# A change to a kernel

A Trainium2 kernel in raw Bass. Each change is traced through the code before it is run; then its result is given, and at the end why.

## The inputs

From the reference program:

~~~python
D_MODEL = 1024
BATCH = 1
SEQ = 256
DEPTH = 1
PLE_DIM = 256
MIX_WIDTH = D_MODEL
HG_WIDTH = D_MODEL // 2
HG_HEADS = 4
HG_DK = HG_WIDTH // HG_HEADS
HG_DV = HG_WIDTH // HG_HEADS
HG_CHUNK = 64
SB_WIDTH = MIX_WIDTH - HG_WIDTH
SB_HEADS = 8
SB_DH = SB_WIDTH // SB_HEADS
SB_BLOCK = 128
D_FF = -(-8 * D_MODEL // (3 * 256)) * 256
IN_COLS = 4 * HG_WIDTH + 3 * SB_WIDTH
EPS = 1e-6
D_MIX = D_MODEL
D_LRU = D_MIX // 2
LRU_HEADS = 8
LRU_HEAD_DIM = D_LRU // LRU_HEADS
CONV_WIDTH = 4
LRU_C = 8.0
D_GLA = D_MIX - D_LRU
GLA_HEADS = 4
GLA_DV = D_GLA // GLA_HEADS
GLA_DK = GLA_DV // 2
GLA_GATE_RANK = 16
GLA_GATE_NORM = 16.0
GLA_CHUNK = 64
N_GROUPS = 4
EXPERTS_PER_GROUP = 8
N_EXPERTS = N_GROUPS * EXPERTS_PER_GROUP
TOP_K = 2
D_EXPERT = D_MODEL // 2
MOE_BLOCK = 256
D_IN_PROJ = 2 * D_LRU + 2 * GLA_HEADS * GLA_DK + 2 * D_GLA + GLA_GATE_RANK
_drawn_inputs = setup_inputs
def setup_inputs(seed=0):
    out = dict(first_inputs(seed))
    for name, value in second_inputs(seed + 1).items():
        if name != "x":
            out[name + "_2"] = value
    return out
def setup_inputs(seed=0):
    import zlib
    import numpy as np
    out = dict(_drawn_inputs(seed))
    spreads = {}
    factors = {'conv_b_2': 3.393,
     'lru_br_2': 23.312,
     'lru_bi_2': 7.56,
     'gla_ba_2': 8.0,
     'b_coarse_2': 28.581,
     'b_fine_2': 8.0}
    for name, (base, spread) in spreads.items():
        noise = np.random.default_rng([zlib.crc32(name.encode()), seed]).standard_normal(out[name].shape)
        drawn = base * np.exp(spread * noise) if base else spread * noise
        out[name] = __import__('jax').numpy.asarray(drawn.astype(out[name].dtype))
    for name, factor in factors.items():
        out[name] = (out[name] * factor).astype(out[name].dtype)
    return out
~~~

## The kernel

This version passes the check below. Parts that the changes do not touch are left out, as marked.

~~~python
from contextlib import ExitStack
import concourse.bass as bass
from concourse import mybir
F32 = mybir.dt.float32
F32R = mybir.dt.float32r
I32 = mybir.dt.int32
U32 = mybir.dt.uint32
ALU = mybir.AluOpType
ACT = mybir.ActivationFunctionType
AX = mybir.AxisListType
P = 128
EPS = 1e-6
# ... lines 13 to 15 left out
def build_program(nc, d, out):
    T, D = d["x"].shape[1:]
    KT = D // P
    TT = T // P
    D_FF = d["w_down"].shape[1]
# ... lines 21 to 43 left out
    NO = -(-NE // NBUF) * NBUF
    CH = 2048
    assert (T, D, DE, NE) == (256, 1024, 512, 32) and HW == 512
    ctx = ExitStack()
    with ctx:
# ... lines 49 to 85 left out
        for engine, steps in (
                ("act_a", (("gain_ready", 1), ("x_hi", 8), ("hT_ready", 4), ("vec_ready", 2), ("pT_ready", 1), ("lb_ready", 2),
                           ("csig_ready", 1), ("hg_sig", 4), ("vtok_ready", 4),
                           ("half_kept", 2 * (levels - 1)), ("a_ready", 8),
                           ("pp_out", 4))),
                ("act_b", (("lam", 3), ("glr_out", 1), ("gv_out", 2), ("ga", 5), ("ge_ready", 4),
# ... lines 92 to 119 left out
        def sem(name):
            name, _ = shared.get(name, (name, 0))
            if name not in sems:
                sems[name] = ctx.enter_context(nc.semaphore(name))
            return sems[name]
# ... lines 125 to 130 left out
        slot = [Wlo[:, i * CH:(i + 1) * CH] for i in range(6)]
# ... lines 132 to 134 left out
        projR = sb("projR", [P, (IN1 // P) * T])
# ... lines 136 to 155 left out
        ones = sb("ones", [P, T])
# ... lines 157 to 184 left out
        bank = [ctx.enter_context(nc.psum_tensor(f"bank{i}", [P, 512], F32)) for i in range(4)]
        acc = ctx.enter_context(nc.psum_tensor("acc", [P, 4, 512], F32))
# ... lines 187 to 200 left out
        csil = sb("csil", [P, KT])
        cnow = crep[:, KT * 32:KT * 36]
        def upto(name, value=1):
            _, before = shared.get(name, (name, 0))
            return sem(name), value + before
# ... lines 206 to 215 left out
        HALF = CH // 2
# ... lines 217 to 271 left out
        def act_source(act, name, src, at, ready):
            for b in range(4):
                ready(b)
                act.activation(tile(R24_r[:, at[0]:at[0] + KT * T], 2 * b, 2), tile(src, 2 * b, 2),
                               ACT.Copy).then_inc(sem(f"{name}_src_hi"), 1)
# ... lines 277 to 296 left out
        def pe_dense(pe, layer, ready):
# ... lines 298 to 304 left out
            with pe.Fori(1, n // 2) as i:
# ... lines 306 to 324 left out
        def pe_norm(pe, name, n, squares, out):
            for k in range(n):
                if k % 2 == 0:
                    pe.wait_ge(*upto(f"{name}_sq", k // 2 + 1))
                mm = pe.matmul(out, ones[:, 0:P], tile(squares, k),
# ... lines 330 to 349 left out
        GV = projR[:, 20 * T:20 * T + TT * HW]
        TA, TA1, TA2 = 384, 448, 512
        lsx = SV4
        wrb = projR[:, 24 * T:24 * T + HT * P]
        wib = projR[:, 26 * T:26 * T + HT * P]
# ... lines 355 to 402 left out
        Wx += [[w3_gate[:, :], projR[:, 3072:3072 + WSZ], R24[:, 0:WSZ]]]
        MAXWIN = NE + SLOTS // WIN
# ... lines 405 to 413 left out
        def level_k(li):
            return kd[li % 3] if li else tile(projR, 4, 4)
        def blocks(ap, L):
            return ap.rearrange("p (n l) -> p n l", l=2 * L)
        def mod_row(b):
            return slot[9][:, (b - 1) * 512:b * 512] if b else mixin[:, 0:512]
        block = ctx.enter_context(nc.Block())
        ffn_g = d["w_gate_up"][0].rearrange("(k p) n -> p k n", p=P)
        ffn_d = d["w_down"][0].rearrange("(k p) n -> p k n", p=P)
        NF = D_FF // 256
# ... lines 424 to 432 stand in the diff
        def ada_slot(g):
            return ADA_SLOT[g]
        def ada_round(g):
            return ADA_SLOT[:g + 1].count(ADA_SLOT[g])
        @block.sync
        def _(sp):
# ... lines 439 to 446 stand in the diff
            for j in range(2):
                sp_load(sp, proj1, 0, j)
# ... lines 449 to 451 left out
            for i in range(1, IN1 // 512):
# ... lines 453 to 455 left out
                ada_load(i - 1)
            for j in range(2):
                sp.wait_ge(*upto(f"proj1_lo{j}", IN1 // 512 * 2))
            for g in range(6, ADA_FIRST):
                ada_load(g)
# ... lines 461 to 466 stand in the diff
                sp.dma_start(slot[0].rearrange("p (k n) -> p k n", k=KT),
                             ffn_g[:, :, bass.ds(i * 256, 256)]).then_inc(sem("gate_full"), 16)
                if not first:
                    sp.wait_ge(*upto("up_lo", i))
                sp.dma_start(slot[1].rearrange("p (k n) -> p k n", k=KT),
                             ffn_g[:, :, bass.ds(i * 256 + D_FF, 256)]).then_inc(sem("up_full"), 16)
            def ffn_load_out(i, first):
                if not first:
                    sp.wait_ge(*upto("down_lo", i))
                sp.dma_start(slot[4].rearrange("p (k n) -> p k n", k=2),
                             ffn_d[:, bass.ds(i * 2, 2), :]).then_inc(sem("down_full"), 16)
            ffn_load_in(0, True)
            sp_rest(sp, wout1)
# ... lines 480 to 488 stand in the diff
            sp.wait_ge(*upto("wout1_lo0", 4))
            sp.wait_ge(*upto("wout1_lo1", 4))
            sp_dense(sp, pgate)
            sp.wait_ge(*upto("gate_lo", NF))
            sp.wait_ge(*upto("up_lo", NF))
# ... lines 494 to 503 left out
            sp_first(sp, proj2)
# ... lines 505 to 521 stand in the diff
            sp.dma_start(wv[:, :, NG:NL], d["w_fine_2"][0].rearrange("(k p) n -> p k n", p=P)
                          ).then_inc(sem("rw_in"), 16)
# ... lines 524 to 569 left out
            with sp.Fori(1, NO // NBUF) as i:
# ... lines 571 to 577 left out
        def _(pool):
            pool.memset(ones[:, :], 1.0).then_inc(sem("ones_set"), 1)
# ... lines 580 to 589 left out
                               ).then_inc(sem("ident_set"), 1)
# ... lines 591 to 656 left out
            pool.wait_ge(*upto("mod_ready", ADA_B))
# ... lines 658 to 694 left out
        def _(act):
# ... lines 696 to 706 left out
            act.activation(vec[:, 0:KT], bank[4][:, 0:KT], ACT.Copy).then_inc(sem("gain_ready"), 1)
            act.wait_ge(*upto("gain_ready"))
            for k in range(KT):
                act.wait_ge(*upto("xT_done", k // 2 + 1))
                act.activation(tile(R24_r, k), bank[XT_BANKS[k // 2]][:, (k % 2) * T:(k % 2 + 1) * T],
                               ACT.Copy, scale=v("attn_pre_norm", k)).then_inc(sem("x_hi"), 1)
# ... lines 713 to 723 left out
            act.activation(vec[:, KT:NV], bank[4][:, P + KT:P + NV], ACT.Copy).then_inc(sem("vec_ready"), 1)
# ... lines 725 to 735 left out
            act.activation(pT[:, :], bank[5][:, :], ACT.Copy).then_inc(sem("pT_ready"), 1)
# ... lines 737 to 747 left out
            act.activation(T4[:, :], tile(projR, 4, 4), ACT.Sigmoid).then_inc(sem("hg_sig"), 1)
            act.activation(S4[:, :], tile(projR, 0, 4), ACT.Sigmoid).then_inc(sem("hg_sig"), 1)
# ... lines 750 to 752 left out
            act.activation(G4[:, :], tile(projR, 12, 4), ACT.Sigmoid).then_inc(sem("hg_sig"), 1)
            for n, dst in enumerate((V4, SV4)):
                for t in range(TT):
                    act.wait_ge(*upto("vtok_done", n * TT + t + 1))
                    act.activation(dst[:, t * HW:(t + 1) * HW], bank[2 + t][:, :], ACT.Copy
# ... lines 758 to 763 left out
                    act.activation(lb_[:, part], zb[:, part], ACT.Abs).then_inc(sem("sp"), 1)
# ... lines 765 to 770 left out
                                       ).then_inc(sem("sp"), 1)
# ... lines 772 to 777 left out
                                       ).then_inc(sem("sp"), 1)
# ... lines 779 to 782 left out
            for li in range(len(ALL_LEVELS) - 1):
# ... lines 784 to 791 left out
                act.activation(blocks(level_q(li + 1), L)[:, :, 0:L],
                               blocks(level_q(li), L)[:, :, 0:L], ACT.Copy
                               ).then_inc(sem("half_kept"), 1)
                act.activation(blocks(level_k(li + 1), L)[:, :, L:2 * L],
                               blocks(level_k(li), L)[:, :, L:2 * L], ACT.Copy
# ... lines 797 to 799 left out
            act.wait_ge(*upto("ada_done", KT))
            act.activation(mod_row(0), bank[ADA_BANK[0]][:, :], ACT.Copy).then_inc(sem("ada_row"), 1)
# ... lines 802 to 809 left out
            for b in range(2):
                act.wait_ge(*upto("hg_mul", b + 1))
                act.activation(tile(R24_r, 2 * b, 2), tile(mixin, 2 * b, 2), ACT.Copy
                               ).then_inc(sem("wout1_src_hi"), 1)
            for b in range(2):
                act.wait_ge(*upto("osb_done", b + 1))
                for m in range(2):
                    k = 2 * b + m
                    act.activation(tile(R24_r, HT + k), bank[2 + b][:, m * T:(m + 1) * T], ACT.Copy,
# ... lines 819 to 825 left out
            act.activation(slot_r[6], slot[0], ACT.Copy).then_inc(sem("gate_hi"), 1)
            act.wait_ge(*upto("up_full", 16))
            act.activation(slot_r[8], slot[1], ACT.Copy).then_inc(sem("up_hi"), 1)
# ... lines 829 to 839 left out
            for b in range(4):
                act.wait_ge(*upto("h1_ready", b + 1))
                for k in range(2 * b, 2 * b + 2):
                    act.activation(tile(R24_r[:, SRC_HI[0]:SRC_HI[0] + KT * T], k), tile(hT, k), ACT.Copy,
# ... lines 844 to 846 left out
            def ffn_parts(i, last):
                act.wait_ge(*upto("gate_done", i + 1))
                if not last:
                    act.wait_ge(*upto("gate_full", i * 16 + 32))
                    act.activation(slot_r[6], slot[0], ACT.Copy).then_inc(sem("gate_hi"), 1)
                act.wait_ge(*upto("gate_scaled", i + 1))
                act.activation(S4[:, 0:512], S4[:, 0:512], ACT.Silu).then_inc(sem("silu_ready"), 1)
                act.wait_ge(*upto("down_full", i * 16 + 16))
                act.wait_ge(*upto("down_done", i))
                act.activation(slot_r[10], slot[4], ACT.Copy).then_inc(sem("down_hi"), 1)
                act.wait_ge(*upto("hid_ready", i + 1))
                act.activation(T4_r[:, 0:512], S4[:, 512:1024], ACT.Copy).then_inc(sem("hid_hi"), 1)
                if not last:
                    act.wait_ge(*upto("up_full", i * 16 + 32))
                    act.wait_ge(*upto("up_done", i + 1))
                    act.activation(slot_r[8], slot[1], ACT.Copy).then_inc(sem("up_hi"), 1)
            with act.Fori(0, NF - 1) as i:
                ffn_parts(i, False)
            ffn_parts(NF - 1, True)
# ... lines 866 to 874 left out
            for b in range(4):
                act.wait_ge(*upto("pp_done", b + 1))
                act.activation(tile(xk, 2 * b, 2), bank[PP_BANKS[b]][:, :], ACT.Copy
# ... lines 878 to 903 left out
            for k in range(KT):
                act.wait_ge(*upto("nmix2_out", k + 1))
                act.activation(tile(R24_r[:, SRC_HI[0]:SRC_HI[0] + KT * T], k), tile(uT, k), ACT.Identity,
# ... lines 907 to 912 stand in the diff
            act.wait_ge(*upto("proj2_out0", IN2_FULL // 512))
            act.wait_ge(*upto("proj2_out1", IN2_FULL // 512))
            for t in range(TT):
                act.wait_ge(*upto("gv_done", t + 1))
                act.activation(GV[:, t * HW:(t + 1) * HW], bank[5 + t][:, :], ACT.Copy
                               ).then_inc(sem("gv_out"), 1)
            act.wait_ge(*upto("ga_done"))
            for k in range(GLA_QT):
                act.activation(lsx[:, k * T:(k + 1) * T], bank[4][:, k * T:(k + 1) * T], ACT.Identity,
                               bias=v("gla_ba_2", k)).then_inc(sem("ga"), 1)
            act.wait_ge(*upto("ga", 2))
            act.activation(lsx[:, 512:1024], lsx[:, 0:512], ACT.Abs).then_inc(sem("ga"), 1)
            act.wait_ge(*upto("ga", 3))
            act.activation(lsx[:, 512:1024], lsx[:, 512:1024], ACT.Exp, scale=-1.0
                           ).then_inc(sem("ga"), 1)
            act.wait_ge(*upto("ga", 4))
            act.activation(lsx[:, 512:1024], lsx[:, 512:1024], ACT.Ln, bias=1.0
                           ).then_inc(sem("ga"), 1)
# ... lines 931 to 949 left out
            act.activation(tile(projR, 16, 4), tile(projR, 16, 4), ACT.Silu
                           ).then_inc(sem("gout_ready"), 1)
            for b in range(2):
# ... lines 953 to 955 left out
                act.activation(tile(XC, 2 * b, 2), bank[b][:, :], ACT.Copy).then_inc(sem("og_out"), 1)
# ... lines 957 to 960 left out
            act_first(act, wout2)
            for b in range(2):
# ... lines 963 to 971 stand in the diff
            act_norm(act, "nffn2", hT, KT, D, lambda b: act.wait_ge(*upto("x2_ready", 2 * b + 2)))
            shift("nffn2", 3 * KT)
            act.wait_ge(*upto("lgt_done"))
            act.activation(lgT, bank[0][0:NL, 0:T], ACT.Copy).then_inc(sem("lgt_out"), 1)
# ... lines 976 to 978 left out
            act.activation(gt2band, bank[2][:, 0:256], ACT.Copy).then_inc(sem("gt2_band"), 1)
            act.wait_ge(*upto("tok_done", 4))
            for b in range(4):
                act.activation(h2_hi[:, b * 512:(b + 1) * 512], bank[4 + b][:, :], ACT.Copy
# ... lines 983 to 986 left out
            for n, at in enumerate((12, 13, 7, 8)):
                for t in range(TT):
                    act.activation(slot_diag[n * TT + t], ident[:, :],
                                   ACT.Copy, scale=rs[:, at * TT + t:at * TT + t + 1]
                                   ).then_inc(sem("slot_diag"), 1)
            for k in range(KT):
                act.wait_ge(*upto("xs_done", k + 1))
                act.activation(xs_tile(k), bank[k % 2][:, :], ACT.Copy
                               ).then_inc(sem("xs_out"), 1)
            act.wait_ge(*upto("tbl_ready"))
            def expert(i, par):
                windows = act.value_load(tbl[0:1, bass.ds(i * NBUF + (NW_AT + par), 1)],
                                         min_val=0, max_val=NWIN)
                with act.If(windows > 0):
                    before = act.value_load(tbl[0:1, bass.ds(i * NBUF + (WB_AT + par), 1)],
                                            min_val=0, max_val=MAXWIN)
                    def window(now):
# ... lines 1004 to 1007 left out
                        act.activation(
                            hidT.rearrange("p (c s) -> p c s", c=2),
                            bank[2][:, 0:T].rearrange("p (c s) -> p c s", c=2)
                            [:, :, 2 * WIN:P], ACT.Copy).then_inc(sem("ht_out"), 1)
                        act.wait_ge(*upto("y_scaled", now))
                        act.activation(yp_hi, yb, ACT.Copy).then_inc(sem("yp_hi"), 1)
                    window(before + 1)
                    with act.If(windows > 1):
                        with act.Fori(1, NWIN) as w:
# ... lines 1017 to 1020 left out
            with act.Fori(0, NO // NBUF) as i:
# ... lines 1022 to 1032 left out
        def _(pe):
# ... lines 1034 to 1045 left out
            def ada(g):
                b, k = ADA_GROUPS[g]
                pe.wait_ge(*upto(f"ada_full{ada_slot(g)}", 16 * ada_round(g)))
                for j in range(4):
                    mm = pe.matmul(bank[ADA_BANK[b]][32 * j:32 * j + 32, :], crep[:, k * 32:(k + 1) * 32],
                                   slot[ada_slot(g)][:, j * 512:(j + 1) * 512],
                                   start=(k == 0), stop=(k == KT - 1), skip_group_check=True)
                mm.then_inc(sem("ada_done"), 1)
# ... lines 1054 to 1064 left out
            for k in range(KT):
                if k % 2 == 0:
                    pe.wait_ge(*upto("n1_sq", k // 2 + 1))
                mm = pe.matmul(bank[7][:, 0:T], ones[:, 0:P], tile(mixin, k),
# ... lines 1069 to 1078 left out
            with pe.Fori(1, IN1 // 512) as r:
# ... lines 1080 to 1083 left out
            for g in range(3):
                ada(g)
            pe.wait_ge(*upto("proj1_out0", IN1 // 512))
            pe.wait_ge(*upto("proj1_out1", IN1 // 512))
            for n, first in enumerate((8, 24)):
                for t in range(TT):
                    if n:
                        pe.wait_ge(*upto("vtok_ready", t + 1))
                    for c in range(4):
                        mm = pe.transpose(bank[2 + t][:, c * P:(c + 1) * P],
                                          half(projR, first + c, t), ident[:, :])
                    mm.then_inc(sem("vtok_done"), 1)
            pe.wait_ge(*upto("vtok_ready", 2 * TT))
            for h in range(SB_HEADS):
# ... lines 1098 to 1100 left out
                q, k = tile(projR, 16 + h // 2)[r, :], tile(projR, 20 + h // 2)[r, :]
# ... lines 1102 to 1104 left out
            for g in range(3, 6):
                ada(g)
# ... lines 1107 to 1109 left out
            for h in range(HG_HEADS):
                for t in range(TT):
                    mm = pe.matmul(bank[2 + h // 2][:, (h % 2) * T + t * P:(h % 2) * T + (t + 1) * P],
                                   half(projR, 4 + h, t), half(projR, h, t), start=True, stop=True)
# ... lines 1114 to 1130 left out
            for g in range(6, ADA_FIRST):
                ada(g)
            def mod(b):
                pe.wait_ge(*upto("ada_row", b + 1))
                for c in range(4):
                    mm = pe.transpose(bank[ADA_BANK[b]][:, c * P:(c + 1) * P],
                                      mod_row(b)[:, c * P:(c + 1) * P], ident[:, :])
                mm.then_inc(sem("mod_done"), 1)
# ... lines 1139 to 1150 left out
            mod(0)
# ... lines 1152 to 1204 left out
            def down(i, first, last):
                pe.wait_ge(*upto("down_lo", i + 1))
                pe.wait_ge(*upto("hid_lo", i + 1))
                for k in range(2):
                    x_hi, x_lo = T4_r[:, k * T:(k + 1) * T], T4_r[:, 512 + k * T:512 + (k + 1) * T]
                    for m in range(KT):
                        o = bank[2 + m // 2][:, (m % 2) * T:(m % 2 + 1) * T]
                        c = slice(k * D + m * P, k * D + (m + 1) * P)
                        pe.matmul(o, slot_r[10][:, c], x_hi,
                                  start=(first and k == 0 and m % 2 == 0), stop=False,
                                  skip_group_check=True)
                        pe.matmul(o, slot_r[10][:, c], x_lo, start=False, stop=False,
                                  skip_group_check=True)
                        mm = pe.matmul(o, slot_r[11][:, c], x_hi, start=False,
                                       stop=(last and k == 1), skip_group_check=True)
# ... lines 1220 to 1228 left out
            with pe.Fori(1, NF - 1) as i:
# ... lines 1230 to 1232 left out
            down(NF - 1, False, True)
# ... lines 1234 to 1237 left out
            pe.wait_ge(*upto("hid_ready", NF))
            for b in range(4):
                if PP_BANKS[b] == 2:
                    pe.wait_ge(*upto("nfpost_out", 2))
                for m in range(2):
                    for k in range(PLE // P):
                        mm = pe.matmul(bank[PP_BANKS[b]][:, m * T:(m + 1) * T],
                                       slot[5][:, k * D + (2 * b + m) * P:k * D + (2 * b + m + 1) * P],
                                       tile(pT, k), start=(k == 0), stop=(k == PLE // P - 1))
                mm.then_inc(sem("pp_done"), 1)
# ... lines 1248 to 1254 stand in the diff
                mm = pe.matmul(bank[4][0:GATE_RANK, 0:T], wlr[:, k * GATE_RANK:(k + 1) * GATE_RANK],
                               tile(uT, k), start=(k == 0), stop=(k == KT - 1))
            mm.then_inc(sem("glr_done"), 1)
            pe.wait_ge(*upto("proj2_out0", IN2_FULL // 512))
            pe.wait_ge(*upto("proj2_out1", IN2_FULL // 512))
            for t in range(TT):
                for c in range(4):
                    mm = pe.transpose(bank[5 + t][:, c * P:(c + 1) * P], half(projR, 12 + c, t),
                                      ident[:, :])
                mm.then_inc(sem("gv_done"), 1)
            pe.wait_ge(*upto("glr_out"))
            for k in range(GLA_QT):
# ... lines 1267 to 1275 stand in the diff
                    mm = pe.matmul(bank[b0 + k // 2][:, (k % 2) * T:(k % 2 + 1) * T],
                                   w[:, k * P:(k + 1) * P], tile(XC, k), start=True, stop=True)
                mm.then_inc(sem("lgate_done"), 1)
            for n, L in enumerate((0, 64, P)):
# ... lines 1280 to 1282 left out
                for h in range(GLA_HEADS):
                    r = slice((h % 2) * 64, (h % 2) * 64 + 64)
                    for t in range(TT):
# ... lines 1286 to 1289 left out
                        mm = pe.matmul(bank[6 + h % 2][:, at + t * P:at + (t + 1) * P],
                                       k2[n % 2][r, at + kt * P:at + (kt + 1) * P],
                                       q2[n % 2][r, at + qt * P:at + (qt + 1) * P],
# ... lines 1293 to 1300 stand in the diff
            for h in range(GLA_HEADS):
                o = bank[h // 2][:, (h % 2) * T:(h % 2 + 1) * T]
# ... lines 1303 to 1305 left out
                xat = (h % 2) * T + (h // 2) * P
                pe.matmul(o[:, P:T], v0, SX2[:, xat:xat + P], start=True, stop=False)
# ... lines 1308 to 1316 stand in the diff
                mm = pe.matmul(bank[2 + h // 2][:, (h % 2) * T:(h % 2 + 1) * T], ones[:, 0:P],
# ... lines 1318 to 1327 stand in the diff
            pe.wait_ge(*upto("gt2_diag"))
            for k in range(KT):
                mm = pe.matmul(bank[2][(k // 2) * WIN:(k // 2 + 1) * WIN, (k % 2) * P:(k % 2 + 1) * P],
                               ones[:, 0:WIN], gt2_diag[:, k * P:(k + 1) * P], start=True, stop=True)
# ... lines 1332 to 1337 left out
            pe.matmul(bank[0][0:NL, 0:T], bcf[:, :], ones[0:1, 0:T], start=False, stop=True
# ... lines 1339 to 1351 left out
            pe.matmul(bank[1][0:NE, 3 * NE:3 * NE + 1], A0, ones[:, 0:1], start=True, stop=False)
            pe.matmul(bank[1][0:NE, 3 * NE:3 * NE + 1], A1, ones[:, 0:1], start=False, stop=True)
            pe.matmul(bank[1][:, 0:NE], tri_lt[:, :], A0, start=True, stop=True)
            pe.matmul(bank[1][:, NE:2 * NE], ones[:, 0:P], A0, start=True, stop=False)
            pe.matmul(bank[1][:, NE:2 * NE], tri_lt[:, :], A1, start=False, stop=True)
            pe.matmul(bank[1][:, 2 * NE:3 * NE], ones[:, 0:P], A0, start=True, stop=False)
            pe.matmul(bank[1][:, 2 * NE:3 * NE], ones[:, 0:P], A1, start=False, stop=True
# ... lines 1359 to 1369 left out
            for k in range(KT):
# ... lines 1371 to 1374 left out
                if k == 6:
                    pe.wait_ge(*upto("perm_set", 2))
                    pe.matmul(bank[3][:, 0:NV5 * NO + 1], ones[0:NE, 0:P], permv, start=True, stop=True
# ... lines 1378 to 1390 left out
            for n in range(4 * TT):
                mm = pe.matmul(bank[2 + n // 4][:, (n % 4) * P:(n % 4 + 1) * P], ones[:, 0:P],
# ... lines 1393 to 1405 left out
            def expert(i, par):
# ... lines 1407 to 1409 left out
                with pe.If(windows > 0):
# ... lines 1411 to 1445 left out
                    with pe.If(windows > 1):
                        with pe.Fori(1, NWIN) as w:
# ... lines 1448 to 1451 left out
            with pe.Fori(0, NO // NBUF) as i:
                expert(i, 0)
            total = pe.value_load(tbl[0:1, NV5 * NO:NV5 * NO + 1], min_val=1, max_val=MAXWIN)
            pe.wait_ge(*upto("yp_lo", total))
            combine(True).then_inc(sem("comb_done"), 1)
        @block.vector
        def _(dve):
# ... lines 1459 to 1517 left out
            for h in range(SB_HEADS):
# ... lines 1519 to 1521 left out
                dve.scalar_tensor_tensor(out=zb[:, h * 384:(h + 1) * 384], in0=bank[h % 4][:, 0:384],
                                         scalar=SCALE_SB, in1=bigm[:, :], op0=ALU.mult, op1=ALU.add
# ... lines 1524 to 1560 left out
            dve.tensor_tensor(level_q(0), tile(projR, 0, 4), T4[:, :], ALU.mult
                              ).then_inc(sem("qk_ready"), 1)
            collect(0, 2, DIAG)
            for li in range(len(LEVELS)):
                grow(li)
                collect(li + 1, 2 * (li % 2), li)
                if li == 6:
                    dve.wait_ge(*upto("sp", 6))
                    for n in range(2):
                        c = slice(n * 1536, (n + 1) * 1536)
                        dve.scalar_tensor_tensor(out=lb_[:, c], in0=zb[:, c], scalar=0.0, in1=lb_[:, c],
                                                 op0=ALU.max, op1=ALU.add).then_inc(sem("lm_ready"), 1)
# ... lines 1573 to 1579 left out
            def mod(b):
                dve.wait_ge(*upto("mod_done", b + 1))
                dve.tensor_tensor(
                    modT[:, b * 16:(b + 1) * 16].rearrange("p (j c) -> p j c", c=4),
                    bank[ADA_BANK[b]][:, :].rearrange("p (c j r) -> p j c r", c=4, r=32)[:, :, :, 0],
                    badaT[:, b * 16:(b + 1) * 16].rearrange("p (j c) -> p j c", c=4), ALU.add
                ).then_inc(sem("mod_ready"), 1)
            for h in range(SB_HEADS):
                c = slice(h * 384, (h + 1) * 384)
                dve.wait_ge(*upto("sx_done", h + 1))
                dve.tensor_tensor(zb[:, c], bank[4 + h % 2][:, 0:384], zb[:, c], ALU.add
                                  ).then_inc(sem("sx_ready"), 1)
            mod(0)
# ... lines 1593 to 1598 left out
            for b in range(2):
                dve.wait_ge(*upto("nhg_sq", b + 1))
                dve.tensor_tensor(tile(mixin, 2 * b, 2), bank[b][:, :], tile(projR, 12 + 2 * b, 2),
# ... lines 1602 to 1615 left out
            def lo(raw, hi, dst, name, count):
                dve.wait_ge(*upto(f"{name}_hi", count))
                dve.tensor_tensor(dst, raw, hi.bitcast(F32), ALU.subtract
                                  ).then_inc(sem(f"{name}_lo"), 1)
            def mix_out(c):
# ... lines 1621 to 1631 left out
                dve.tensor_tensor(tile(mixT, 2 * c, 2), tile(mixT, 2 * c, 2), T4[:, 0:512], ALU.add
                                  ).then_inc(sem("mix_out"), 1)
            dve_rinv(dve, "nhg")
            lo(slot[0], slot_r[6], slot_r[7], "gate", 1)
# ... lines 1636 to 1652 left out
            def h1(b):
# ... lines 1654 to 1658 left out
                dve.tensor_tensor(tile(hT, 2 * b, 2), tile(hT, 2 * b, 2), tile(mixT, 2 * b, 2), ALU.add
# ... lines 1660 to 1668 left out
            lo(slot[1], slot_r[8], slot_r[9], "up", 1)
            dve_rinv(dve, "nffn")
# ... lines 1671 to 1683 stand in the diff
                dve.tensor_tensor(S4[:, 512:1024], S4[:, 0:512], bank[1][:, :], ALU.mult
                                  ).then_inc(sem("hid_ready"), 1)
                dve.wait_ge(*upto("hid_ready", i + 1))
                lo(S4[:, 512:1024], T4_r[:, 0:512], T4_r[:, 512:1024], "hid", i + 1)
                if not last:
                    lo(slot[1], slot_r[8], slot_r[9], "up", i + 2)
            def mod_gain(n, name, sc, ready):
                dve.scalar_tensor_tensor(out=gs[:, n * KT:(n + 1) * KT], in0=modT[:, sc:sc + KT],
                                         scalar=1.0, in1=vec[:, VO[name]:VO[name] + KT],
                                         op0=ALU.add, op1=ALU.mult).then_inc(sem(ready), 1)
            dve.wait_ge(*upto("mod_ready"))
# ... lines 1695 to 1699 left out
            dve.tensor_tensor(lru[:, HT:2 * HT], lru[:, HT:2 * HT], lru[:, 0:HT], ALU.subtract
                              ).then_inc(sem("lam_v"), 1)
# ... lines 1702 to 1710 stand in the diff
                for m in range(2):
                    k = 2 * b + m
# ... lines 1713 to 1721 left out
            def h2(b):
# ... lines 1723 to 1725 left out
                dve.tensor_tensor(tile(hT, 2 * b, 2), tile(hT, 2 * b, 2), tile(mixT, 2 * b, 2), ALU.add
# ... lines 1727 to 1733 left out
            def h3(b):
# ... lines 1735 to 1739 left out
                dve.tensor_tensor(tile(hT, 2 * b, 2), tile(hT, 2 * b, 2), tile(mixT, 2 * b, 2), ALU.add
# ... lines 1741 to 1757 left out
            def proj2_source(b):
                for k in range(2 * b, 2 * b + 2):
                    dve.wait_ge(*upto("proj2_src_hi", k + 1))
                    dve.scalar_tensor_tensor(out=tile(src_lo, k), in0=tile(uT, k), scalar=modT[:, k:k + 1],
                                             in1=tile(src_hi, k).bitcast(F32), op0=ALU.add,
# ... lines 1763 to 1768 stand in the diff
                dve.tensor_scalar(tile(XC, k), tile(projR, k), v("conv_w_2", 3 * HT + k),
                                  v("conv_b_2", k), ALU.mult, ALU.add).then_inc(sem("conv"), 1)
            for sh in range(1, 4):
                for k in range(HT):
                    dve.wait_ge(*upto("conv", HT * (sh - 1) + k + 1))
                    dve.scalar_tensor_tensor(
                        out=tile(XC, k)[:, sh:T], in0=tile(projR, k)[:, 0:T - sh],
                        scalar=v("conv_w_2", (3 - sh) * HT + k), in1=tile(XC, k)[:, sh:T],
                        op0=ALU.mult, op1=ALU.add).then_inc(sem("conv"), 1)
            dve.wait_ge(*upto("ga", 5))
# ... lines 1779 to 1783 left out
            for c in range(8):
                dve.tensor_tensor_scan(b64[:, c * 64:(c + 1) * 64], ones[:, 0:64],
                                       ls[:, c * 64:(c + 1) * 64], 0.0, ALU.mult, ALU.add
                                       ).then_inc(sem("b64_ready"), 1)
            for k in range(GLA_QT):
                dve.tensor_tensor_scan(b256[:, k * T:(k + 1) * T], ones[:, 0:T],
                                       ls[:, k * T:(k + 1) * T], 0.0, ALU.mult, ALU.add
# ... lines 1791 to 1793 left out
            gq, gk = tile(projR, 8, 2), tile(projR, 10, 2)
# ... lines 1795 to 1844 left out
            y = tile(projR, 4, 4)
# ... lines 1846 to 1848 left out
            dve.tensor_scalar(gel, gel, GELU_CUBIC, 1.0, ALU.mult, ALU.add
# ... lines 1850 to 1856 left out
            dve.scalar_tensor_tensor(out=th, in0=T4[:, :], scalar=1.0, in1=th, op0=ALU.add,
                                     op1=ALU.mult).then_inc(sem("lru_m"), 1)
            dve.wait_ge(*upto("gelu_tanh"))
            dve.scalar_tensor_tensor(out=gel, in0=gel, scalar=1.0, in1=y, op0=ALU.add, op1=ALU.mult
# ... lines 1861 to 1865 left out
            for k in range(HT):
                dve.tensor_tensor_scan(tile(T4, k), tile(A8, k), tile(G4, k), 0.0, ALU.mult, ALU.add
# ... lines 1868 to 1884 left out
            for b in range(2):
                dve.wait_ge(*upto("og_normed", b + 1))
                c = slice(b * 512, (b + 1) * 512)
# ... lines 1888 to 1896 stand in the diff
            dve.wait_ge(*upto("wout2_out1", 2))
            for k in range(KT):
                dve.scalar_tensor_tensor(out=tile(hT, k), in0=tile(mixT2, k),
                                         scalar=modT[:, 2 * KT + k:2 * KT + k + 1], in1=tile(hT, k),
                                         op0=ALU.mult, op1=ALU.add).then_inc(sem("x2_ready"), 1)
# ... lines 1902 to 1904 left out
            def step(ins):
                ins.then_inc(sem("route"), 1)
# ... lines 1907 to 1925 left out
            def first_of(eq, iota, dst, n, i):
                step(dve.scalar_tensor_tensor(out=eq, in0=eq, scalar=-1000.0, in1=iota,
                                              op0=ALU.mult, op1=ALU.add))
# ... lines 1929 to 1932 left out
            step(dve.tensor_reduce(val(2), tab(0, NG), AX.X, ALU.add))
            step(dve.reciprocal(val(2), val(2)))
            step(dve.tensor_scalar(tab(128, NG), tab(128, NG), -NEG_BIG, NEG_BIG, ALU.mult, ALU.add))
            grp = rt[:, 128:128 + TT * NG].unsqueeze(2).to_broadcast([P, TT * NG, EPG])
            step(dve.tensor_copy(rt[:, 192:192 + TT * NE].rearrange("p (g e) -> p g e", e=EPG), grp))
            step(dve.tensor_tensor(tab(192), tab(192), lgv[:, :, NG:NL], ALU.add))
# ... lines 1939 to 1941 left out
            step(dve.scalar_tensor_tensor(out=tab(192), in0=tab(TA1), scalar=2 * NEG_BIG,
                                          in1=tab(192), op0=ALU.mult, op1=ALU.add))
# ... lines 1944 to 1946 left out
            dve.tensor_tensor(tab(TA), tab(TA1), tab(TA2), ALU.add).then_inc(sem("a_set"), 1)
# ... lines 1948 to 1954 left out
            step(dve.tensor_scalar(val(7), val(4), 1.0, None, ALU.add))
# ... lines 1956 to 1960 left out
            step(dve.tensor_tensor_scan(rt[:, 192:192 + NE], ones[:, 0:NE], rt[:, 256:256 + NE], 0.0,
                                        ALU.mult, ALU.add))
# ... lines 1963 to 1965 left out
            step(dve.tensor_tensor(
                tab(320), bank[1][:, 0:2 * NE].rearrange("p (t n) -> p t n", t=TT),
                rt[:, 192:192 + NE].unsqueeze(1).to_broadcast([P, TT, NE]), ALU.add))
            for c, ta in enumerate((TA1, TA2)):
                step(dve.tensor_tensor(tab(ta), tab(ta), tab(320), ALU.mult))
                step(dve.tensor_reduce(val(12 + c), tab(ta), AX.X, ALU.add))
            dve.drain().then_inc(sem("slots_set"), 1)
            dve.wait_ge(*upto("gt2_rows"))
            for t in range(TT):
# ... lines 1975 to 1977 left out
                dve.scalar_tensor_tensor(out=Psel_r[:, t, :], in0=iot[:, :], scalar=s2,
                                         in1=Psel_r[:, t, :].bitcast(F32), op0=ALU.is_equal, op1=ALU.add
# ... lines 1980 to 1988 left out
            step(dve.tensor_reduce(evals[:, 3:4], permv[:, 0:NWIN], AX.X, ALU.add))
# ... lines 1990 to 1997 left out
            step(dve.scalar_tensor_tensor(out=ordkey, in0=counts3[:, 1:2], scalar=-1000.0,
                                          in1=bank[2][0:NE, 1:2], op0=ALU.mult, op1=ALU.add))
# ... lines 2000 to 2015 left out
            step(dve.tensor_tensor(row.rearrange("p (e w) -> p e w", w=NWIN), inside, by_rank(START),
                                   ALU.add))
            dve.scalar_tensor_tensor(out=slot_ix, in0=past, scalar=10000.0, in1=row, op0=ALU.mult,
                                     op1=ALU.add).then_inc(sem("slot_ix"), 1)
# ... lines 2020 to 2027 left out
            def expert(i, par):
                windows = dve.value_load(tbl[0:1, bass.ds(i * NBUF + (NW_AT + par), 1)],
                                         min_val=0, max_val=NWIN)
                with dve.If(windows > 0):
                    before = dve.value_load(tbl[0:1, bass.ds(i * NBUF + (WB_AT + par), 1)],
                                            min_val=0, max_val=MAXWIN)
                    def window(w, now):
# ... lines 2035 to 2048 left out
                        dve.scalar_tensor_tensor(out=oh, in0=slotrow[:, T:2 * T], scalar=ix_now,
                                                 in1=oh.bitcast(F32), op0=ALU.is_equal,
                                                 op1=ALU.add).then_inc(sem("oh"), 1)
# ... lines 2052 to 2101 left out
~~~

## The check

Each version is built for the chip and then run in the instruction-level simulator with its race detector on. The run must end, and the outputs must be finite and agree with the reference within bounds. A version can fail by a data race, a semaphore race, a deadlock, NaN or inf, wrong values, a read of memory that it has not written, or a refusal by the build. The simulator fills memory that was never written with NaN and refuses most reads of bytes that still belong to an earlier tile. The race detector takes semaphore waits and drains, with what follows from them, as order. Queue order serves between TensorE's matmuls and transposes, except in the row-tile case below; on another engine it does not order a compute instruction's write after an earlier compute instruction's read, whatever the distance. It also counts as data races, when nothing orders them, two engines on one PSUM bank and 32-partition quadrant, reads included; two matmuls from different row tiles of one tiling mode into one bank and quadrant; and two Pool instructions in which different Q7 cores both read or both write the same 16 partitions, the cores being counted from each operand's start partition. A wait on an engine's compute instruction covers its earlier compute instructions. Most reads of SBUF or PSUM bytes last written under another tensor's name are refused, padding included.

## Change 1, to the kernel above

~~~diff
--- before.py
+++ after.py
@@ -424,9 +424,12 @@
         ada_w = d["w_ada_2"][0].rearrange("(k p) n -> p k n", p=P)
         ADA_B = 6 * D // CH
         ADA_GROUPS = [(b, k) for b in range(ADA_B) for k in range(KT)]
-        ADA_SLOT = (2, 3, 4, 5, 10, 11, 0, 1) + (8, 5, 11, 0, 1) * 4
-        ADA_FIRST, ADA_RING = KT, 5
-        ADA_BANK = (6, 5, 4)
+        ADA_SLOT = (2, 3, 4, 5, 10, 11, 0, 1)
+        ADA_FIRST = KT
+        ADA_BANK = (6, 5, 3)
+        ADA_REST = [(b, k) for k in range(KT) for b in range(1, ADA_B)]
+        ada_raw = [projR[:, 2 * CH:3 * CH], slot[5]]
+        ada_sum = [None, projR[:, 0:CH], projR[:, CH:2 * CH]]
         WOUT1_BANKS = ((4, 5), (0, 1))
         PP_BANKS = (0, 1, 6, 2)
         XT_BANKS = (2, 3, 5, 6)
@@ -439,8 +442,6 @@
             sp.dma_start(vrow[0:KT, :], vector_rows("attn_pre_norm")).then_inc(sem("gain_in"), 16)
             def ada_load(g):
                 b, k = ADA_GROUPS[g]
-                if g >= ADA_FIRST + ADA_RING:
-                    sp.wait_ge(*upto("ada_done", g - ADA_RING + 1))
                 sp.dma_start(slot[ada_slot(g)],
                              ada_w[:, k, b * CH:(b + 1) * CH]
                              ).then_inc(sem(f"ada_full{ada_slot(g)}"), 16)
@@ -461,6 +462,12 @@
             sp.wait_ge(*upto("ada_done", 2))
             sp_first(sp, wout1)
             sp.wait_ge(*upto("ada_done", KT))
+            def ada_rest(m):
+                b, k = ADA_REST[m]
+                if m >= 2:
+                    sp.wait_ge(*upto("ada_mac", m - 1))
+                sp.dma_start(ada_raw[m % 2], ada_w[:, k, b * CH:(b + 1) * CH]
+                             ).then_inc(sem(f"ada_raw{m % 2}"), 16)
             def ffn_load_in(i, first):
                 if not first:
                     sp.wait_ge(*upto("gate_lo", i))
@@ -480,9 +487,16 @@
             sp.wait_ge(*upto("wout1_done0", 2))
             sp.wait_ge(*upto("wout1_done1", 2))
             ffn_load_out(0, True)
-            with sp.Fori(1, NF) as i:
+            ada_rest(0)
+            ada_rest(1)
+            for i in range(1, NF):
                 ffn_load_in(i, False)
+                if 2 * i < len(ADA_REST):
+                    ada_rest(2 * i)
                 ffn_load_out(i, False)
+                if 2 * i < len(ADA_REST):
+                    ada_rest(2 * i + 1)
+            sp.wait_ge(*upto("ada_mac", len(ADA_REST)))
             sp.dma_start(slot[5].rearrange("p (k n) -> p k n", k=PLE // P),
                          d["ple_proj"][0].rearrange("(k p) n -> p k n", p=P)
                          ).then_inc(sem("pproj_full"), 16)
@@ -505,17 +519,12 @@
             sp.wait_ge(*upto("pp_done", 4))
             sp.wait_ge(*upto("pgate_done1", 2))
             sp.wait_ge(*upto("h3_ready", 4))
-            for g in range(ADA_FIRST, ADA_FIRST + 3):
-                ada_load(g)
             sp_rest(sp, proj2)
             sp.wait_ge(*upto("pgate_lo0", 4))
             sp.wait_ge(*upto("pgate_lo1", 4))
             sp_first(sp, wout2)
             for j in range(2):
                 sp.wait_ge(*upto(f"proj2_lo{j}", IN2_FULL // 512 * 2))
-            for g in range(ADA_FIRST + 3, len(ADA_GROUPS)):
-                ada_load(g)
-            sp.wait_ge(*upto("ada_done", len(ADA_GROUPS)))
             wv = wcf[:, 0:KT * NL].rearrange("p (k n) -> p k n", k=KT)
             sp.dma_start(wv[:, :, 0:NG], d["w_coarse_2"][0].rearrange("(k p) n -> p k n", p=P)
                           ).then_inc(sem("rw_in"), 16)
@@ -907,6 +916,9 @@
                                bias=modT[:, k:k + 1]).then_inc(sem("proj2_src_hi"), 1)
             act.wait_ge(*upto("proj2_src_lo", KT))
             shift("nmix2", 0)
+            for b in range(1, ADA_B):
+                act.wait_ge(*upto("ada_summed", b))
+                act.activation(mod_row(b), bank[ADA_BANK[b]][:, :], ACT.Copy).then_inc(sem("ada_row"), 1)
             act_dense(act, proj2, projR)
             act.wait_ge(*upto("glr_done"))
             act.activation(glr[:, :], bank[4][0:GATE_RANK, 0:T], ACT.Copy).then_inc(sem("glr_out"), 1)
@@ -963,9 +975,6 @@
                 act.wait_ge(*upto("og_ss", b + 1))
                 act.activation(rms[:, b * 512:(b + 1) * 512], bank[2 + b][:, :], ACT.Sqrt,
                                bias=epsc[:, :], scale=1.0 / P).then_inc(sem("og_rms"), 1)
-            for b in range(1, ADA_B):
-                act.wait_ge(*upto("ada_done", (b + 1) * KT))
-                act.activation(mod_row(b), bank[ADA_BANK[b]][:, :], ACT.Copy).then_inc(sem("ada_row"), 1)
             act_source(act, "wout2", mixin, SRC_LO,
                        lambda b: act.wait_ge(*upto("mix2_ready", max(1, b))))
             act_dense(act, wout2, mixT2)
@@ -1248,7 +1257,17 @@
             pe_dense(pe, pgate, lambda k: pe.wait_ge(*upto("pgate_src_lo", k // 2 + 1)))
             pe_norm(pe, "nmix2", KT, xk, bank[7][:, 0:T])
             pe.wait_ge(*upto("pp_out", 4))
+            pe.wait_ge(*upto("ada_mac", len(ADA_REST)))
+            pe.wait_ge(*upto("pgate_out1", 2))
+            for b in range(1, ADA_B):
+                for j in range(4):
+                    mm = pe.matmul(bank[ADA_BANK[b]][32 * j:32 * j + 32, :], ones[:, 0:32],
+                                   ada_sum[b][:, j * 512:(j + 1) * 512], start=True, stop=True,
+                                   skip_group_check=True)
+                mm.then_inc(sem("ada_summed"), 1)
             pe_dense(pe, proj2, lambda k: pe.wait_ge(*upto("proj2_src_lo", k + 1)))
+            for b in range(1, ADA_B):
+                mod(b)
             pe.wait_ge(*upto("nmix2_shift", KT))
             pe.wait_ge(*upto("sw_in", 16 * 6))
             for k in range(KT):
@@ -1267,9 +1286,6 @@
                 mm = pe.matmul(bank[4][:, k * T:(k + 1) * T], wa2[:, k * P:(k + 1) * P], glr[:, :],
                                start=True, stop=True)
             mm.then_inc(sem("ga_done"), 1)
-            pe.wait_ge(*upto("gv_out", 1))
-            for g in range(ADA_FIRST, ADA_FIRST + 5):
-                ada(g)
             pe.wait_ge(*upto("conv", 4 * HT))
             for b0, w in ((0, wrb), (2, wib)):
                 for k in range(HT):
@@ -1293,8 +1309,6 @@
                                        start=True, stop=True)
                     if h >= GLA_HEADS - 2:
                         mm.then_inc(sem("gl_done"), 1)
-            for g in range(ADA_FIRST + 5, ADA_FIRST + 7):
-                ada(g)
             pe.wait_ge(*upto("gl_out", 6))
             pe.wait_ge(*upto("gv_out", TT))
             pe.wait_ge(*upto("lgate_out", 2 * HT))
@@ -1308,9 +1322,6 @@
                 mm = pe.matmul(o[:, P:T], v1, S4[:, at + P:at + T], start=False, stop=True)
                 if h % 2:
                     mm.then_inc(sem("og_done"), 1)
-            pe.wait_ge(*upto("ga", 2))
-            for g in range(ADA_FIRST + 7, ADA_FIRST + 13):
-                ada(g)
             for h in range(GLA_HEADS):
                 if h % 2 == 0:
                     pe.wait_ge(*upto("og_sq", h // 2 + 1))
@@ -1318,10 +1329,6 @@
                                tile(sq, h), start=True, stop=True)
                 if h % 2:
                     mm.then_inc(sem("og_ss"), 1)
-            for g in range(ADA_FIRST + 13, len(ADA_GROUPS)):
-                ada(g)
-            for b in range(1, ADA_B):
-                mod(b)
             pe.wait_ge(*upto("og_rms", 2))
             pe_dense(pe, wout2, lambda k: pe.wait_ge(*upto("wout2_src_lo", k // 2 + 1)))
             pe_norm(pe, "nffn2", KT, sq, bank[7][:, 0:T])
@@ -1671,13 +1678,30 @@
             dve.wait_ge(*upto("nffn_rinv"))
             ffn_rr = rms[:, T:2 * T]
             dve.tensor_tensor(ffn_rr, rms_of("nffn"), rms_of("nffn"), ALU.mult).then_inc(sem("r_sq"), 1)
+            def ada_mac(m, a, z):
+                b, k = ADA_REST[m]
+                raw, total, c = ada_raw[m % 2][:, a:z], ada_sum[b][:, a:z], csil[:, k:k + 1]
+                dve.wait_ge(*upto(f"ada_raw{m % 2}", 16 * (m // 2 + 1)))
+                if k == 0:
+                    ins = dve.tensor_scalar(total, raw, c, None, ALU.mult)
+                else:
+                    dve.wait_ge(*upto("ada_mac", m - 1))
+                    ins = dve.scalar_tensor_tensor(out=total, in0=raw, scalar=c, in1=total,
+                                                   op0=ALU.mult, op1=ALU.add)
+                if z == CH:
+                    ins.then_inc(sem("ada_mac"), 1)
             def ffn_parts(i, last):
                 dve.wait_ge(*upto("gate_done", i + 1))
                 dve.wait_ge(*upto("hid_ready", i))
                 dve.tensor_tensor(per_token(S4[:, 0:512]), per_token(bank[0][:, :]), rinv_of("nffn"),
                                   ALU.mult).then_inc(sem("gate_scaled"), 1)
+                if 2 * i < len(ADA_REST):
+                    ada_mac(2 * i, 0, CH)
+                    ada_mac(2 * i + 1, 0, HALF)
                 if not last:
                     lo(slot[0], slot_r[6], slot_r[7], "gate", i + 2)
+                if 2 * i < len(ADA_REST):
+                    ada_mac(2 * i + 1, HALF, CH)
                 lo(slot[4], slot_r[10], slot_r[11], "down", i + 1)
                 dve.wait_ge(*upto("silu_ready", i + 1))
                 dve.wait_ge(*upto("up_done", i + 1))
@@ -1702,9 +1726,8 @@
             dve.wait_ge(*upto("lam_v", 2))
             dve.tensor_scalar(lru[:, 2 * HT:3 * HT], lru[:, HT:2 * HT], LRU_C, None, ALU.mult
                               ).then_inc(sem("lam_v"), 1)
-            with dve.Fori(0, NF - 1) as i:
-                ffn_parts(i, False)
-            ffn_parts(NF - 1, True)
+            for i in range(NF):
+                ffn_parts(i, i == NF - 1)
             dve_first(dve, pgate)
             for b in range(4):
                 dve.wait_ge(*upto("nfpost_sq", b + 1))
@@ -1763,6 +1786,9 @@
                                              op1=ALU.subtract).then_inc(sem("proj2_src_lo"), 1)
             staged(u2, proj2_source)
             dve_dense(dve, proj2)
+            for b in range(1, ADA_B):
+                mod(b)
+            dve.wait_ge(*upto("mod_ready", ADA_B))
             dve.wait_ge(*upto("proj2_out0", IN2_FULL // 512))
             dve.wait_ge(*upto("proj2_out1", IN2_FULL // 512))
             for k in range(HT):
@@ -1888,9 +1914,6 @@
                 dve.tensor_tensor(A8[:, c], A8[:, c], tile(projR, 16 + 2 * b, 2), ALU.mult
                                   ).then_inc(sem("mix2_ready"), 1)
             dve_source(dve, "wout2", mixin, SRC_LO)
-            for b in range(1, ADA_B):
-                mod(b)
-            dve.wait_ge(*upto("mod_ready", ADA_B))
             mod_gain(1, "g_ffn_2", 4 * KT, "gs2_ready")
             dve_dense(dve, wout2)
             dve.wait_ge(*upto("wout2_out0", 2))
~~~

### Trace

1. The hunks, in order.
- Constants: `ADA_SLOT` cut to 8, `ADA_BANK = (6, 5, 3)`, new `ADA_REST` (16 pairs, `ADA_B = 3`), `ada_raw = [projR[:, 4096:6144], slot[5]]`, `ada_sum[1] = projR[:, 0:2048]`, `ada_sum[2] = projR[:, 2048:4096]`.
- `ada_load`: ring wait removed.
- SP `ada_rest`: DMA into `ada_raw[m % 2]`; semaphores `ada_raw0/1`, `ada_mac`.
- SP FFN loop unrolled; wait `ada_mac` 16 before the `ple_proj` load into `slot[5]`.
- SP late `ada_load` calls and the wait `ada_done` 24 removed.
- ACT: `mod_row(b)` copies moved ahead of `act_dense(act, proj2, projR)`, on `ada_summed`.
- ACT: old copies removed.
- PE: summing matmuls into banks 5 and 3; `mod(1)`, `mod(2)` after proj2.
- PE: four `ada(g)` blocks removed, with waits `gv_out` 1 and `ga` 2.
- DVE: `ada_mac`, called in `ffn_parts`.
- DVE: FFN loop unrolled.
- DVE: `mod(b)` moved to after `dve_dense(dve, proj2)`.
- DVE: old `mod(b)` removed.

2. Counts. D_FF = 2816, NF = 11. SP: m = 0, 1 ahead of the loop, then i = 1..7 give m = 2..15. DVE: i = 0..7 give m = 0..15, one `ada_mac` increment per m (only `z == CH`), total 16. Even m is b = 1 in `ada_raw[0]`, odd m is b = 2 in `slot[5]`, k = m // 2. Raw waits: m = 0 needs 16, m = 7 needs `ada_raw1` 64, m = 15 needs 128. All match the loads issued.

3. Ring reuse. Load m waits `ada_mac >= m - 1`, the completion of mac m - 2, the last reader of that buffer. For odd m the increment sits on the second half; the check counts a wait on an instruction as covering the engine's earlier ones, so the first half is covered. One DMA per semaphore is in flight at a time, so no wait can be met by two different loads. The accumulation into `total` for k ≥ 1 waits `ada_mac, m - 1`, which is the previous writer of the same `ada_sum[b]`. For k = 0 the sum is overwritten by `tensor_scalar`, so nothing unwritten is read.

4. Is there a cycle? SP trip 1: gate load waits `gate_lo` 1, up load `up_lo` 1 (both before DVE's loop); `ada_rest(2)` waits mac 0; down load waits `down_lo` 1; `ada_rest(3)` waits `ada_mac` 2. DVE trip 0: mac 0, half of mac 1, `lo(gate, 2)` (needs `gate_full` 32, issued first in SP trip 1), mac 1's end, `lo(down, 1)`. DVE trip i needs raws 2i, 2i+1 from SP trip i, which needs only `gate_lo` i, `up_lo` i, `down_lo` i and `ada_mac` 2i, all from DVE trip i - 1 (`lo(up, i)` falls in trip i - 2). Trip 7 is the same with m = 14, 15. The dependency always points one trip back.

5. First loads against old readers. `ada_rest(0)` overwrites `projR[:, 4096:6144]`, tiles 16..23, read by PE's q, k matmuls. SP has waited `wout1_done0/1` 2, later PE instructions, which covers them. `ada_rest(1)` overwrites `slot[5]`, read by `ada(3)`; SP waited `ada_done, KT`. Whether wout1 stages weights in `slot[5]` is in lines left out. SP's printed `wout1_lo` waits come after the loop, and ACT's or DVE's reads of such staging would feed PE's wout1 matmuls, which `wout1_done` 2 follows.

6. DVE writes into `projR[:, 0:4096]`. Earlier readers include ACT's `half_kept` copies and sigmoids, PE's HG matmuls, and DVE's own `tile(projR, 12 + 2 * b, 2)` read in the `nhg` loop. Queue order does not cover that last one. Chain: that instruction writes `mixin`, ACT waits `hg_mul`, increments `wout1_src_hi`, PE runs wout1, SP waits `wout1_done`, issues raw 0, and DVE waits `ada_raw0` 16 before writing. ACT's and PE's earlier reads come before those same increments. The mac 0 write is therefore ordered after all of them.

7. `csil` is a new read on DVE. Its writer is left out. The PE version used `crep[:, k*32:(k+1)*32]`, and `csig_ready` is an early ACT step; that `csil[:, k]` holds the same value is not printed. A [128, 1] fp32 pointer scalar on all-SBUF operands at partition 0 is legal. Summing `csil[p,k] * w[p,k,n]` over k on DVE and over p with `ones[:, 0:32]` gives the same rows that `ada(g)` put in each quadrant.

8. Summing matmuls. Each is `start=True, stop=True` into quadrant j of bank 5 or 3, K = 128, a column tile as in `ada`. The Trainium skill, PSUM — Partial Sum Buffer, states that `first_mm` clears bits only for the quadrants written, so the four do not disturb each other. Are the banks free? The down accumulator sits in banks 2..5; its `nfpost` readers precede pgate's source, which PE has waited on. `PP_BANKS = (0, 1, 6, 2)` excludes both banks. PE adds `pgate_out1` 2; pgate's own banks are left out. The data are ordered by `ada_mac` 16.

9. Does proj2 overwrite `ada_sum` early? `act_dense(act, proj2, projR)` follows ACT's wait `ada_summed` 2, whose matmuls are the last readers of `ada_sum`. Whether proj2's matmuls target bank 3 or 5 before ACT's copy is read depends on `pe_dense`, left out; none of the printed waits there name `ada_row`.

10. `mod_row(1)`, `mod_row(2)` are `slot[9][:, 0:1024]`, previously the FFN `up` lo weights, read by PE before `ada_summed`. The dense layers' staging slots are not printed; the old ring (8, 5, 11, 0, 1) stayed off `slot[9]`. `ada_row` counts 2 and 3 match PE's `mod(b)` waits. ACT's copies need only `ada_summed`, which PE reaches before proj2, so no cycle forms.

11. After `mod(b)`. PE transposes into banks 5 and 3; DVE reads them after `mod_done`. PE then writes `bank[5 + t]` for `gv_done` after only `proj2_out0/1`. Does anything order DVE's read of bank 5 in `mod(1)` before that write? DVE's `mod(1)` comes after `dve_dense(dve, proj2)`, so any `proj2_out` it increments precedes the read. ACT's increments come from `act_dense`, which has no printed wait on `mod_ready`. The printed PE waits between `mod(2)` and the transposes are `nmix2_shift`, `sw_in`, `proj2_out0`, `proj2_out1`; `nmix2_shift` comes from ACT before the new copies. None follows DVE's `mod(1)`. With t = 0 PE writes `bank[5][:, 0:512]` while DVE may read `bank[5]`. The Trainium skill, PSUM — Partial Sum Buffer, states that two engines on one bank and quadrant collide. The stretch of PE code here is printed without gaps. Before the change, `mod(b)` ran long after `gv_out`, guarded by the removed wait `gv_out` 1.

12. Bank 3 is next written by the `lgate` matmuls after `conv, 16`, which DVE increments after `mod_ready` 3; that one is ordered. The removed `ga` 2 wait guarded bank 4, no longer used by ada. Unrolling adds instructions only.

13. Weighing. Ring, counts and accumulation close. The bank 5 pair, DVE's `mod(1)` read against PE's `gv` transposes, has no ordering chain in printed lines on any schedule. The possible faults in steps 5, 9 and 10 would mostly be races too. The forecast is a data race on PSUM bank 5.

Verdict before the run: it fails with a data race (chance of passing: 8 in 100).

### Result

The version failed with a data race.

~~~text
PsumBankConflict: PSUM bank conflict (core 0): PE WRITE(acc) and the earlier DVE READ(acc) both use PSUM bank 5, partitions 0-31, and nothing orders them: the earlier instruction is DVE instruction #355 and engine PE is only synchronized with DVE instructions through #354.
Prior Instruction I-5253 : DVE TensorTensor wait:S[mod_done]>=2 out=[dt.float32@modT_set+16:[[48, 128], [1, 16]]] in=[dt.float32@acc_set+512:[[2048, 128], [32, 4], [128, 4]], dt.float32@badaT_set+16:[[48, 128], [1, 16]]] op=AluOpType.add  update:S[mod_ready]++1
Current Instruction I-3458 :  PE Matmult wait:S[proj1_bank1_out]>=13 out=[dt.float32@acc_set+512:[[2048, 128], [1, 128]]] in=[dt.float32@ident_set:[[128, 128], [1, 128]], dt.float32@projR_set+3072:[[7168, 128], [1, 128]]] start_tensor_calc=True stop_tensor_calc=True is_transpose=True tile_size=(128, 128) tile_position=(0, 0) 
~~~

## Trying a fix

Step 11 found this: DVE #355, waiting `mod_done` 2, is `mod(1)` reading bank 5; PE's I-3458 is the first `gv` transpose, synchronized only through #354. The repair needs a PE wait on `mod_ready` there; `ADA_B` covers both `mod` reads, and bank 3 already has `conv`.

~~~diff
--- before.py
+++ after.py
@@ -1277,4 +1277,5 @@
             pe.wait_ge(*upto("proj2_out0", IN2_FULL // 512))
             pe.wait_ge(*upto("proj2_out1", IN2_FULL // 512))
+            pe.wait_ge(*upto("mod_ready", ADA_B))
             for t in range(TT):
                 for c in range(4):
~~~

`mod(0)`, `mod(1)` and `mod(2)` bring `mod_ready` to 3, so PE writes bank 5 after both reads. DVE needs only proj2 and `mod_done` 3, both issued earlier by PE, so no cycle forms. The main risk is a hidden second fault: Pool's wait on `mod_ready`, `ADA_B` now ends earlier, and SP's load into `wcf` lost its `ada_done` wait. What both touch is left out, yet the repair itself looks sound. Chance of passing: 66 in 100.

The patched version passed the check.

The run confirms that the added wait closes the bank 5 pair and that no second fault shows; the patched version was not run on a chip. It is a cure. Count 2 would cover bank 5's read; `ADA_B` also holds PE for `mod(2)`. The forecast's risks at Pool and `wcf` rested on left-out lines; neither appeared.

## Why change 1 failed

The rule that decides the case is the check's, and the Trainium skill, PSUM — Partial Sum Buffer, states it too: two engines on one bank and quadrant must be ordered. Before the change the `gv` transposes came first in PE's order, and DVE's `mod(1)` read waited on a later `mod_done`.

A chip is exposed as well (not run). An overlap raises `PSUM_COLLISION`, and an early transpose overwrites the bytes that become `modT[:, 16:32]`.

The trace in hindsight. Step 11 decided it and listed PE's waits correctly. One clause holds but concerns another pair: "`mod(b)` ran long after `gv_out`, guarded by the removed wait `gv_out` 1". That wait covered ACT's read of bank 5 before PE's `ada(g)` writes; DVE's read waited on `mod_done`. Step 4 is false in one detail: `gate_lo` i comes from DVE trip i - 2, as `up_lo` i does, since trip i calls `lo(..., "gate", i + 2)`; its finding of no cycle stands.

Steps 5, 7, 8, 9 and 10 rested on left-out lines: `slot[5]` staging, the writer of `csil`, pgate's and proj2's banks, `slot[9]`. The patched version keeps all of those unchanged, so the simulator finds no fault there, and `csil` gives values within bounds.

To carry over. When a PSUM-reading step is moved earlier in a raw Bass kernel, find the next access by another engine to each bank and quadrant it reads, and check that a wait of that engine, directly or through a chain of waits, can be met only after the read has completed. Waits on work the reader's engine finished before the read do not cover it.
